# A change to a kernel

A Trainium2 kernel in raw Bass for eight cores. Each change is traced through the code before it is run; then its result is given, and at the end why.

## The inputs

From the reference program:

~~~python
D_MODEL = 1024
BATCH = 4
SEQ = 4096
DEPTH = 1
DN_HEADS = 4
DN_HEAD_K = 128
DN_HEAD_V = 128
DN_CONV = 4
DN_CHUNK = 64
DF_HEADS = 4
DF_HEAD = 64
DF_BLOCK = 128
ROPE_THETA = 500000.0
ROPE_DIM = DF_HEAD // 4
FFN_DIM = 2816
FFN_CONV = 3
EPS = 1e-6
POS_OFFSET_MAX = 1024
DN_QK = DN_HEADS * DN_HEAD_K
DN_V = DN_HEADS * DN_HEAD_V
DF_QK = 2 * DF_HEADS * DF_HEAD
DF_V = DF_HEADS * 2 * DF_HEAD
MIX_WIDTH = DN_V + DF_V
IN_SIZES = (DN_QK, DN_QK, DN_V, DN_V, DN_HEADS, DN_HEADS, DF_QK, DF_QK, DF_V)
IN_WIDTH = sum(IN_SIZES)
IN_SPLITS = tuple(sum(IN_SIZES[:i + 1]) for i in range(len(IN_SIZES) - 1))
def setup_inputs(seed: int = 0) -> dict:
    key = jax.random.key(seed)
    ks = jax.random.split(key, 24)
    f32 = jnp.float32
    L = DEPTH
    def nrm(k, shape, scale):
        return jax.random.normal(k, shape, f32) * scale
    def gain(k, n):
        return 1.0 + 0.02 * jax.random.normal(k, (L, n), f32)
    x = jax.random.normal(ks[0], (BATCH, SEQ, D_MODEL), f32)
    offset = jax.random.randint(ks[1], (BATCH, 1), 0, POS_OFFSET_MAX, dtype=jnp.int32)
    positions = offset + jnp.arange(SEQ, dtype=jnp.int32)[None, :]
    dt = jnp.exp(jax.random.uniform(ks[2], (L, DN_HEADS), f32, math.log(1e-3), math.log(1e-1)))
    dn_dt_bias = dt + jnp.log(-jnp.expm1(-dt))
    dn_a_log = jnp.log(jax.random.uniform(ks[3], (L, DN_HEADS), f32, 1.0, 16.0))
    return {
        'x': x,
        'positions': positions,
        'norm1_w': gain(ks[4], D_MODEL),
        'w_in': nrm(ks[5], (L, D_MODEL, IN_WIDTH), D_MODEL ** -0.5),
        'dn_conv_w': nrm(ks[6], (L, DN_CONV, 2 * DN_QK + DN_V), DN_CONV ** -0.5),
        'dn_a_log': dn_a_log,
        'dn_dt_bias': dn_dt_bias,
        'dn_norm_w': gain(ks[7], DN_HEAD_V),
        'df_q_norm_w': gain(ks[8], DF_HEAD),
        'df_k_norm_w': gain(ks[9], DF_HEAD),
        'df_lambda_q1': nrm(ks[10], (L, DF_HEAD), 0.1),
        'df_lambda_k1': nrm(ks[11], (L, DF_HEAD), 0.1),
        'df_lambda_q2': nrm(ks[12], (L, DF_HEAD), 0.1),
        'df_lambda_k2': nrm(ks[13], (L, DF_HEAD), 0.1),
        'df_subln_w': gain(ks[14], 2 * DF_HEAD),
        'w_out': nrm(ks[15], (L, MIX_WIDTH, D_MODEL), MIX_WIDTH ** -0.5),
        'norm2_w': gain(ks[16], D_MODEL),
        'w_up': nrm(ks[17], (L, D_MODEL, 2 * FFN_DIM), D_MODEL ** -0.5),
        'ffn_conv_w': nrm(ks[18], (L, FFN_CONV, 2 * FFN_DIM), FFN_CONV ** -0.5),
        'ffn_conv_b': nrm(ks[19], (L, 2 * FFN_DIM), 0.02),
        'w_down': nrm(ks[20], (L, FFN_DIM, D_MODEL), FFN_DIM ** -0.5),
    }
~~~

## The kernel

This version passes the check below. Parts that the changes do not touch are left out, as marked.

~~~python
import contextlib
import math
import numpy as np
import ml_dtypes
import concourse.bass as bass
import concourse.mybir as mybir
from concourse.bass_utils import run_bass_kernel_spmd
F32 = mybir.dt.float32
BF16 = mybir.dt.bfloat16
I32 = mybir.dt.int32
F32R = mybir.dt.float32r
ALU = mybir.AluOpType
# ... lines 13 to 17 left out
NOB = 17
# ... lines 19 to 24 left out
    def __init__(self, sem, events, step=1):
        self.sem = sem
        self.at = {}
# ... lines 28 to 34 left out
    def step(self, key, engine, ns, rank, after=(), banks=(), table=None, late=100):
        self.steps[key] = (engine, ns, rank, after, banks, table, late)
    def run(self):
        self.order, self.engine, self.bank, self.freed, self.end = {}, {}, {}, {}, {}
        steps = self.steps
        left, follow = {}, {}
        for key, (engine, ns, rank, after, banks, table, late) in steps.items():
# ... lines 42 to 101 left out
def build_program():
# ... lines 103 to 118 left out
    P, A, V, G, SP = nc.tensor, nc.scalar, nc.vector, nc.gpsimd, nc.sync
    es = contextlib.ExitStack()
    def sem(name):
        return es.enter_context(nc.semaphore(name))
    def tally(name, events, step=1):
        return Tally(sem(name), events, step)
    def sb(stack, name, shape, dt, side=None):
        return stack.enter_context(nc.sbuf_tensor(name, shape, dt, side=side))
    def bufs(stack, name, n, shape, dt):
        return [sb(stack, "%s_%d" % (name, i), shape, dt) for i in range(n)]
    def banks(stack, name, n, dt=F32):
        shape = [128, 512] if dt == F32 else [128, 1024]
        return [stack.enter_context(nc.psum_tensor("%s_%d" % (name, i), shape, dt)) for i in range(n)]
# ... lines 132 to 139 left out
    mixA = sb(rs_, "mixA", [128, NOB * 512], BF16, side="right")
# ... lines 141 to 147 left out
    identb = cb[:, 0:128]
# ... lines 149 to 157 left out
    ph = contextlib.ExitStack()
# ... lines 159 to 204 left out
    mixB = sb(rs_, "mixB", [128, NOB * 512], BF16, side="right")
    at = contextlib.ExitStack()
# ... lines 207 to 210 left out
    ph = contextlib.ExitStack()
# ... lines 212 to 220 left out
    sqd = bufs(ph, "sqd", 2, [128, 512], BF16)
    rsd = bufs(ph, "rsd", 2, [128, 512], F32)
    qn = bufs(ph, "qn", 2, [128, 512], BF16)
    u1 = bufs(ph, "u1", 2, [128, 512], F32)
    u2 = bufs(ph, "u2", 2, [128, 512], F32)
    df_ps = banks(ph, "dfps", 3)
    dn_nrm = banks(ph, "dfnrm", 2)
    df_rot = banks(ph, "dfrot", 2)
    df_v = banks(ph, "dfv", 1)
    ph.close()
    ph = contextlib.ExitStack()
    Wo = sb(rs_, "Wo", [128, 8 * 1024], BF16, side="right")
    NPT = 5
    PT = bufs(ph, "PT", NPT, [128, 1024], BF16)
    raw = sb(ph, "raw", [128, 1024], F32)
    hPT = sb(ph, "hPT", [128, 256], BF16)
    PaccP = bufs(ph, "PaP", 2, [128, 1024], BF16)
    PaccO = bufs(ph, "PaO", 2, [128, 1024], BF16)
    rec = sb(ph, "rec", [128, 1024], F32)
    rms = sb(ph, "rms", [128, 512], F32)
    osqd = sb(ph, "osqd", [128, 512], BF16)
    pO = wide_banks(ph, "pO", 1)[0]
    SLOT = wide_banks(ph, "slot", 3)
    ph.close()
    at.close()
# ... lines 246 to 252 stand in the diff
    Wd = sb(fh, "Wd", [128, 11 * 1024], BF16)
    ph = contextlib.ExitStack()
    w2r = sb(ph, "w2r", [128, D], F32)
    xr = bufs(ph, "xr", 3, [128, D], F32)
    hr = hts
    hsq = sb(ph, "hsq", [128, D], BF16)
# ... lines 259 to 265 stand in the diff
    wup1 = sb(ph, "wup1", [128, 11 * 2048], BF16)
    uacc = [bufs(ph, "uacc%d" % a, 2, [128, 384], F32) for a in range(3)]
    sgt = bufs(ph, "sg", 2, [128, 384], F32)
    actT = [bufs(ph, "act%d" % a, 11, [128, 384], BF16) for a in range(2)]
    up_ps = banks(ph, "upps", 6)
    dn_ps2 = banks(ph, "downps", 2)
    ph.close()
    fh.close()
    def wup(pas, i, w, k):
        if pas == 0:
            t, j, n = (wbuf, i, 9) if i < 9 else (wup0b, i - 9, 2)
        else:
            t, j, n = wup1, i, 11
        o = ((k * 2 + w) * n + j) * 128
        return t[:, o:o + 128]
    const_in = sem("const_in")
    setup = tally("setup", ["expA", "negA", "l1", "s1", "l2", "s2", "expl", "lam", "onesr", "subln"])
    pool_setup = sem("pool_setup")
    phase = sem("phase")
    KC, QC, VC, ZC = (4, 5, 6, 7), (0, 1, 2, 3), (8, 9, 10, 11), (12, 13, 14, 15)
    TTS = range(8)
    def own_tile(tt):
        return tt >= 3
    def own(c):
        return c >= OB0
    def tile_chains(tt):
# ... lines 292 to 307 left out
    for b in range(NB):
        tt = b // 4
        at = b - 6.5
        step(("xl", b), "sp", 100, at, [("xn", b - 3)], late=4500 if b >= 4 else 9000)
        step(("sq", b), "act", 1060, at, [("xl", b), ("xT", b - 2), ("xn", b - 4)])
        step(("xln", b), "act", 210, at, [("sq", b)], table="exp")
# ... lines 314 to 318 left out
    for tt in TTS:
        at = 4 * tt - 4.8
# ... lines 321 to 331 left out
        for i, cc in enumerate(chains):
            at = 4 * tt - 4.7 + 3.0 * i / len(chains)
            N = 512 - first_col(tt, cc)
            f = wide[N]
# ... lines 336 to 346 left out
            if N == 512:
# ... lines 348 to 350 left out
            step(("t0", tt, cc), "dve", 490 * f, at + 0.1, [("st", tt, cc), ("hi", tt, cc)] + acc_free)
# ... lines 352 to 358 left out
            else:
# ... lines 360 to 362 left out
                step(("nm", tt, cc), "pe", 300 * f, at + 0.2, [("q2", tt, cc)] + ([("mu",) + qks[m - 3]] if m >= 3 else []), banks=[("proj", [("ln", tt, cc)])])
                step(("ln", tt, cc), "act", 600 * f, at + 0.2, [("nm", tt, cc)] + ([("mu",) + qks[m - 3]] if m >= 3 else []), table="exp")
                step(("rx", tt, cc), "act", 630 * f, at + 0.2, [("ln", tt, cc)], table="exp")
# ... lines 366 to 369 left out
        at = 4 * tt - 2.9
# ... lines 371 to 378 left out
        at = c - 2.6
# ... lines 380 to 415 left out
        at = c - 0.3
# ... lines 417 to 433 left out
    on = {e: tally("dn_" + e, plan.order[e]) for e in ("pe", "act", "dve", "pool")}
# ... lines 435 to 456 left out
        per = 2 if own_tile(tt) else 1
# ... lines 458 to 483 left out
    rp_dve = tally("rp_dve", [e for tt in TTS for e in [("pc", tt), ("rm", tt)] + [(s, tt, t) for t in range(2) for s in ("a", "ni", "nf", "sb")]])
    rp_act = tally("rp_act", [("sin", tt, t) for tt in TTS for t in range(2)])
    ev = []
    df_walk(lambda n: ev.append(("proj", n)), lambda n: ev.append(("pn", n)), lambda b: ev.append(("v", b)), lambda n: ev.append(("pq", n)), lambda tt: None)
    df_pe = tally("df_pe", ev)
    ev = []
    df_walk(lambda n: ev.append(("sqd", n)), lambda n: ev.extend([("ln", n), ("rs", n)]), lambda b: ev.append(("v", b)), lambda n: None, lambda tt: None)
    df_act = tally("df_act", ev)
    df_dve = tally("df_dve", [e for n in range(NDF + 1) for e in ([("qn", n)] if n < NDF else []) + ([(s, n - 1) for s in ("u1", "u2", "add")] if n > 0 else [])])
# ... lines 493 to 522 left out
    at_pe = tally("at_pe", ev)
    uses = [e for e in ev if e[0] not in ("O", "hO")]
    use_n = {e: n for n, e in enumerate(uses)}
    at_act = tally("at_act", [a for e in uses for a in {"hS": [("hP",)], "S": [("P",) + e[1:]], "den": [("dl",) + e[1:], ("dr",) + e[1:]], "ms": [("ml",) + e[1:], ("mr",) + e[1:]]}[e[0]]])
# ... lines 527 to 536 left out
            if t - 2 in ms_step:
                mix(ms_step[t - 2])
    ev = []
    dve_at_walk(lambda: ev.append(("hm",)), lambda p: ev.extend(([("m", p)] if pairs[p][1] >= groups[pairs[p][0]][2] else []) + [("acc", p)]),
                lambda g: ev.append(("raw", g)), lambda g: ev.extend([("o", g), ("oc", g)]), lambda g: ev.append(("mix", g)))
    at_dve = tally("at_dve", ev)
    at_pool = tally("at_pool", [("sq", g) for g in range(NG)])
    def slot(e):
        return SLOT[use_n[e] % 3]
    def slot_free(e):
        n = use_n[e] - 3
        return at_act.at[({"hS": "hP", "S": "P", "den": "dl", "ms": "ml"}[uses[n][0]],) + uses[n][1:]] if n >= 0 else 0
    def both(t):
        return t[:, :].rearrange("p (m t) -> p m t", m=2)
    def of_group(t, g):
        return t[:, 0:16] if g == 0 else t[:, 0:1024]
    def of_map(t, g, m):
        if g == 0:
            return t[:, 0:16].rearrange("p (h m t) -> p h m t", m=2, t=2)[:, :, m, :]
        return t[:, m * 512:(m + 1) * 512].rearrange("p (b t) -> p b t", t=128)
    def of_one(t, g):
        return t[:, 0:8].rearrange("p (h t) -> p h t", t=2) if g == 0 else t[:, 0:512].rearrange("p (b t) -> p b t", t=128)
    OBS = range(NOB)
    def rows(ob):
        return slice(0, 2) if ob == 0 else slice(0, 128)
    wo_in = sem("wo_in")
# ... lines 563 to 574 stand in the diff
    wup0b_in = sem("wup0b_in")
    wd_in = sem("wd_in")
    h_in = [sem("h_in%d" % j) for j in range(3)]
    h_out = [sem("h_out%d" % j) for j in range(3)]
    DEFER = 3
    def ff_walk(up, down):
        for pas in range(2):
            for tt in range(NFT):
                for i in range(11):
                    up(pas, tt, i)
                    if i == DEFER and (tt > 0 or pas > 0):
                        down(*((pas, tt - 1) if tt > 0 else (pas - 1, NFT - 1)))
        down(1, NFT - 1)
    def ff_blocks(tt):
        return [(FT[tt][0] // 128 + j, j) for j in range(FT[tt][1] // 128)]
    def down_of(pas, tt):
        return [(pas, ob) for ob, j in ff_blocks(tt)]
    ff_pairs = [(pas, tt, i) for pas in range(2) for tt in range(NFT) for i in range(11)]
    ff_n = {e: n for n, e in enumerate(ff_pairs)}
    ff_downs = [(pas, ob) for pas in range(2) for ob in range(16)]
    ff_dn = {e: n for n, e in enumerate(ff_downs)}
    ev = []
    ff_walk(lambda pas, tt, i: ev.extend(("up", pas, tt, i, w) for w in range(2)),
            lambda pas, tt: ev.extend(("dn", pas, ob, h) for ob, j in ff_blocks(tt) for h in range(2)))
    f_pe = tally("f_pe", ev)
    f_act = tally("f_act", [e for n, p in enumerate(ff_pairs + [None]) for e in
# ... lines 601 to 610 left out
    f_dve = tally("f_dve", ev + [("res",) + e + (h,) for e in down_of(1, NFT - 1) for h in range(2)])
# ... lines 612 to 625 left out
    def pe_xT(b):
# ... lines 627 to 629 left out
        for k in range(8):
            ins = P.transpose(out=pT[:, k * 128:(k + 1) * 128], in_=xn[b % 2][:, k * 128:(k + 1) * 128], identity=identb)
        signal(ins, "xT", b)
    def pe_gb(tt):
        ps = proj_bank("gb", tt)
# ... lines 635 to 643 left out
        ps = proj_bank("pj", tt, cc)
# ... lines 645 to 656 left out
    def pe_vT(tt, cc):
# ... lines 658 to 660 left out
        for j in range(4):
            ins = P.transpose(out=pT[:, hs(j)], in_=silb[v_n[tt, cc] % 2][:, hs(j)], identity=identb)
# ... lines 663 to 673 left out
        ps = core_bank("cs", tt)
# ... lines 675 to 687 left out
    def pe_fr(c):
# ... lines 689 to 693 left out
        for h in range(4):
            ins = P.transpose(out=pT[:, hs(h)], in_=kblk[:, hs(h)], identity=identb)
        signal(ins, "fr", c)
    def pe_ro(c):
        ps = core_bank("ro", c)
        pe_bank_free("ro", c)
        P.wait_ge(*done("g", c // 4))
        P.matmul(ps[:, :], lhsT=identb, rhs=negL, start=True, stop=False)
# ... lines 702 to 705 left out
        ps, kblk = core_bank("kk", c), chunk(kTt, c)
# ... lines 707 to 712 left out
    def pe_mT(c):
        ps = core_bank("mT", c)
        pe_bank_free("mT", c)
        P.wait_ge(*done("L0", c))
        for h in range(4):
            ins = P.transpose(out=ps[:, hs(h)], in_=Lt[c % 3][:, hs(h)].bitcast(F32), identity=identf)
        signal(ins, "mT", c)
    def pe_q(c, r):
# ... lines 721 to 725 left out
        elif r == 1:
# ... lines 727 to 729 left out
        elif r <= 5:
# ... lines 731 to 746 left out
    def pe_r2(c):
        ps = core_bank("r2", c)
        pe_bank_free("r2", c)
        P.wait_ge(*done("g", c // 4))
        P.matmul(ps[:, :], lhsT=identb, rhs=negT, start=True, stop=False)
# ... lines 752 to 755 left out
        ps = core_bank("eb", c)
# ... lines 757 to 762 left out
        ps, kblk, qblk = core_bank("qk", c), chunk(kTt, c), chunk(qTt, c)
# ... lines 764 to 770 left out
        ps, kblk = core_bank("W", c), chunk(kTt, c)
# ... lines 772 to 782 left out
        ps = core_bank("V", c)
# ... lines 784 to 790 left out
        ps = core_bank("S", c)
# ... lines 792 to 798 left out
        ps = core_bank("O", c)
# ... lines 800 to 850 left out
        ps = slot(("hS",))
# ... lines 852 to 860 left out
        ps = slot(("S", p))
        if use_n["S", p] >= 3:
            P.wait_ge(at_act.sem, slot_free(("S", p)))
# ... lines 864 to 880 left out
            P.wait_ge(at_act.sem, at_act.at["P", p])
# ... lines 882 to 885 left out
        ins.then_inc(at_pe.sem, 1)
    def pe_den(g):
        ps = slot(("den", g))
        P.wait_ge(at_act.sem, slot_free(("den", g)))
        if g == 0:
            P.wait_ge(at_dve.sem, at_dve.at[("hm",)])
            for kb in range(16):
                ins = P.matmul(ps[:, 0:16], lhsT=pval[:, :], rhs=hPT[:, kb * 16:(kb + 1) * 16], start=(kb == 0), stop=(kb == 15))
        else:
            P.wait_ge(at_dve.sem, at_dve.at["acc", g_last[g]])
            for m in range(2):
                hf = slice(m * 512, (m + 1) * 512)
                P.matmul(ps[:, hf], lhsT=pval[:, :], rhs=PaccP[g % 2][:, hf], start=True, stop=False)
                ins = P.matmul(ps[:, hf], lhsT=onesb, rhs=PaccO[g % 2][:, hf], start=False, stop=True)
        ins.then_inc(at_pe.sem, 1)
    def pe_ms(g):
        n = 8 if g == 0 else 512
        P.wait_ge(at_act.sem, slot_free(("ms", g)))
        P.wait_ge(at_pool.sem, at_pool.at["sq", g])
        P.matmul(slot(("ms", g))[:, 0:n], lhsT=ones128, rhs=osqd[:, 0:n], start=True, stop=True).then_inc(at_pe.sem, 1)
    def pe_wo(ob):
        for half in range(2):
            n = 2 * ob + half
            if n >= 6:
                P.wait_ge(o_dve.sem, o_dve.at["res", (n - 6) // 2, n % 2])
            for m in range(8):
# ... lines 912 to 929 stand in the diff
            for w in range(2):
                P.wait_ge(f_dve.sem, f_dve.at[("c",) + ff_pairs[n - 3] + (0, w)])
# ... lines 932 to 938 stand in the diff
        if tt == 0:
            P.wait_ge(wd_in, 16 * 11 * (pas + 1))
        for ob, j in ff_blocks(tt):
            for half in range(2):
                if (pas, ob) != (0, 0):
                    P.wait_ge(f_dve.sem, f_dve.at["res", *ff_downs[ff_dn[pas, ob] - 1], half])
                for i in range(11):
                    ins = P.matmul(dn_ps2[half][:, :], lhsT=actT[(pas * NFT + tt) % 2][i][:, j * 128:(j + 1) * 128], rhs=Wd[:, i * 1024 + half * 512:i * 1024 + (half + 1) * 512], start=(i == 0), stop=(i == 10))
                ins.then_inc(f_pe.sem, 1)
    def pe_program():
        P.wait_ge(const_in, 48)
        pe_dn()
        phase_end(P, 1)
        df_walk(pe_df_proj, pe_df_norm, pe_df_values, pe_df_rot, lambda tt: None)
        phase_end(P, 2)
# ... lines 954 to 964 stand in the diff
    def act_sq(b):
        A.wait_ge(x_in[b % 3], 16 * (b // 3 + 1))
        if b >= 2:
            A.wait_ge(*done("xT", b - 2))
        if b >= 4:
            A.wait_ge(*done("xn", b - 4))
        signal(A.activation(out=xn[b % 2][:], in_=xt[b % 3][:], func=AF.Square, accum_out=ss[b % 4][:, 0:1]), "sq", b)
    def act_xln(b):
        A.wait_ge(*done("sq", b))
        signal(A.activation(out=ss[b % 4][:, 1:2], in_=ss[b % 4][:, 0:1], func=AF.Ln, bias=EPS, scale=1.0 / D), "xln", b)
    def act_xrs(b):
        A.wait_ge(*done("xln", b))
        signal(A.activation(out=ss[b % 4][:, 2:3], in_=ss[b % 4][:, 1:2], func=AF.Exp, scale=-0.5), "xrs", b)
    def act_xnT(b):
        tt, j = b // 4, b % 4
        A.wait_ge(*done("xT", b))
        if j == 0 and tt > 0:
            A.wait_ge(xs_out, 16 * tt)
            A.wait_ge(*done("gb", tt - 1))
            A.wait_ge(*done("pj", tt - 1, tile_chains(tt - 1)[-1]))
        signal(A.activation(out=xnT3[:, :, j * 128:(j + 1) * 128], in_=as_bf(proj_bank("xT", b)).rearrange("p (k t) -> p k t", k=8), func=AF.Copy), "xnT", b)
    def act_ge1(tt):
        s_ = small[tt % 2]
        A.wait_ge(*done("dt", tt))
        signal(A.activation(out=s_[:, 16:32], in_=s_[:, 0:16], func=AF.Exp), "ge1", tt)
    def act_gsp(tt):
        s_ = small[tt % 2]
        A.wait_ge(*done("ge1", tt))
        signal(A.activation(out=s_[:, 32:48], in_=s_[:, 16:32], func=AF.Ln, bias=1.0), "gsp", tt)
# ... lines 994 to 996 left out
        signal(A.activation(out=small[tt % 2][:, 48:64].rearrange("p (j c) -> p j c", c=4), in_=ps3[:, :, 4:8], func=AF.Exp, scale=-1.0), "ge2", tt)
# ... lines 998 to 1000 left out
        signal(A.activation(out=s_[:, 64:80], in_=s_[:, 48:64], func=AF.Ln, bias=1.0), "gbl", tt)
    def act_gbt(tt):
        A.wait_ge(*done("gbl", tt))
        signal(A.activation(out=bbuf[:, tt * 16:tt * 16 + 16], in_=small[tt % 2][:, 64:80], func=AF.Exp, scale=-1.0), "gbt", tt)
# ... lines 1005 to 1010 left out
        signal(A.activation(out=d3, in_=proj_bank("pj", tt, cc)[:, c0:512].rearrange("p (b t) -> p b t", t=128), func=AF.Silu), "zs", tt, cc)
    def act_st(tt, cc):
# ... lines 1013 to 1019 left out
        signal(A.activation(out=stg[n % 3][:, p0 + 3:515], in_=proj_bank("pj", tt, cc)[:, p0:512], func=AF.Copy), "st", tt, cc)
# ... lines 1021 to 1031 left out
    def act_ln(tt, cc):
# ... lines 1033 to 1037 left out
        signal(A.activation(out=rsb[m % 3][:, c0:512], in_=proj_bank("nm", tt, cc)[:, c0:512], func=AF.Ln, bias=EPS, scale=1.0), "ln", tt, cc)
    def act_rx(tt, cc):
        r_ = rsb[qk_n[tt, cc] % 3][:, first_col(tt, cc):512]
        A.wait_ge(*done("ln", tt, cc))
# ... lines 1042 to 1058 left out
        signal(A.activation(out=sc[tt % 2][:, 0:64], in_=core_bank("cs", tt)[:, 0:64], func=AF.Exp), "sx", tt)
    def act_sy(tt):
        A.wait_ge(*done("cs", tt))
        act_scale_free(tt)
        signal(A.activation(out=sc[tt % 2][:, 80:112], in_=core_bank("cs", tt)[:, 48:80], func=AF.Copy), "sy", tt)
# ... lines 1064 to 1077 left out
    def act_M0(c):
# ... lines 1079 to 1081 left out
        signal(A.activation(out=m_of(c), in_=heads(core_bank("mT", c)[:, :]), func=AF.Copy), "M0", c)
    def act_me(c):
        A.wait_ge(*done("q", c, 0))
        A.wait_ge(*done("R0", c))
        signal(A.activation(out=m_of(c), in_=heads(core_bank("q", c, 0)[:, :]), func=AF.Copy), "me", c)
    def act_ma(c, r):
        A.wait_ge(*done("q", c, r))
        signal(A.activation(out=m_of(c)[:, 0:2, :], in_=half(core_bank("q", c, r), 0), func=AF.Copy), "ma", c, r)
    def act_mb(c, r):
        A.wait_ge(*done("q", c, r))
        A.wait_ge(*done("rb", c, r))
        signal(A.activation(out=m_of(c)[:, 2:4, :], in_=half(core_bank("q", c, r, i=1), 0), func=AF.Copy), "mb", c, r)
    def act_le(c, r):
        A.wait_ge(*done("q", c, r))
        signal(A.activation(out=Lt[c % 3][:], in_=core_bank("q", c, r, i=2 if r < 5 else 1)[:, :], func=AF.Copy), "le", c, r)
# ... lines 1097 to 1104 left out
    def act_vn(c):
# ... lines 1106 to 1110 left out
        signal(A.activation(out=vn[c % 2][:], in_=core_bank("V", c)[:, :], func=AF.Copy), "vn", c)
    def act_Sb(c):
# ... lines 1113 to 1117 left out
        signal(A.activation(out=Sbf[c % 2][:], in_=S32[:], func=AF.Copy), "Sb", c)
# ... lines 1119 to 1122 left out
        signal(A.activation(out=osq[:], in_=core_bank("O", c)[:, :], func=AF.Square), "o2", c)
# ... lines 1124 to 1127 left out
        signal(A.activation(out=rsO[:], in_=core_bank("on", c)[:, :], func=AF.Ln, bias=EPS, scale=1.0), "ol", c)
    def act_or(c):
        A.wait_ge(*done("ol", c))
        signal(A.activation(out=rsO[:], in_=rsO[:], func=AF.Exp, scale=-0.5), "or", c)
    ACT_STEPS = {"sq": act_sq, "xln": act_xln, "xrs": act_xrs, "xnT": act_xnT, "ge1": act_ge1, "gsp": act_gsp, "ge2": act_ge2, "gbl": act_gbl, "gbt": act_gbt,
                 "zs": act_zs, "st": act_st, "si": act_si, "ln": act_ln, "rx": act_rx, "sx": act_sx, "sy": act_sy, "E1": act_E1, "M0": act_M0, "me": act_me,
# ... lines 1134 to 1141 left out
            A.wait_ge(rp_dve.sem, rp_dve.at["sb", tt, 1])
# ... lines 1143 to 1149 left out
        A.activation(out=sqd[n % 2][:, a0:512], in_=df_ps[n % 3][:, a0:512], func=AF.Square).then_inc(df_act.sem, 1)
    def act_df_norm(n):
# ... lines 1152 to 1155 left out
        A.activation(out=rsd[n % 2][:, a0:512], in_=dn_nrm[n % 2][:, a0:512], func=AF.Ln, bias=EPS, scale=1.0).then_inc(df_act.sem, 1)
        A.wait_ge(df_act.sem, df_act.at["ln", n])
        A.activation(out=rsd[n % 2][:, a0:512], in_=rsd[n % 2][:, a0:512], func=AF.Exp, scale=-0.5).then_inc(df_act.sem, 1)
    def act_df_values(b):
        A.wait_ge(df_pe.sem, df_pe.at["v", b])
        A.activation(out=Vd[:, b * 512:(b + 1) * 512], in_=df_v[0][:, :], func=AF.Copy).then_inc(df_act.sem, 1)
    def act_halo():
        A.wait_ge(at_pe.sem, at_pe.at[("hS",)])
        A.activation(out=hPT[:], in_=slot(("hS",))[:, 0:256], func=AF.Exp, scale=0.125).then_inc(at_act.sem, 1)
    def act_exp(p):
        off = pair_off(p)
        A.wait_ge(at_pe.sem, at_pe.at["S", p])
# ... lines 1168 to 1171 left out
            A.activation(out=PT[p % NPT][:], in_=slot(("S", p))[:], func=AF.Exp, scale=0.125).then_inc(at_act.sem, 1)
        else:
            A.activation(out=both(PT[p % NPT])[:, :, off:512], in_=both(slot(("S", p)))[:, :, off:512], func=AF.Exp, scale=0.125).then_inc(at_act.sem, 1)
    def act_den(g):
        A.wait_ge(at_pe.sem, at_pe.at["den", g])
        if g > 0:
            A.wait_ge(at_dve.sem, at_dve.at["o", g - 1])
        A.activation(out=of_group(rec, g), in_=of_group(slot(("den", g)), g), func=AF.Ln, bias=1e-30, scale=1.0).then_inc(at_act.sem, 1)
        A.wait_ge(at_act.sem, at_act.at["dl", g])
        A.activation(out=of_group(rec, g), in_=of_group(rec, g), func=AF.Exp, scale=-1.0).then_inc(at_act.sem, 1)
    def act_ms(g):
        n = 8 if g == 0 else 512
        A.wait_ge(at_pe.sem, at_pe.at["ms", g])
        A.activation(out=rms[:, 0:n], in_=slot(("ms", g))[:, 0:n], func=AF.Ln, bias=EPS, scale=1.0).then_inc(at_act.sem, 1)
        A.wait_ge(at_act.sem, at_act.at["ml", g])
        A.activation(out=rms[:, 0:n], in_=rms[:, 0:n], func=AF.Exp, scale=-0.5).then_inc(at_act.sem, 1)
    def act_hn(ob):
        s_ = hss[ob % 3]
        A.wait_ge(o_dve.sem, o_dve.at["res", ob, 1])
        if ob > 0:
            A.wait_ge(o_act.sem, o_act.at["sq", ob - 1])
        if ob >= 3:
            A.wait_ge(o_dve.sem, o_dve.at["hn", ob - 3])
        r = rows(ob)
        A.activation(out=hsq[r, :], in_=hr[ob % 3][r, :], func=AF.Square, accum_out=s_[r, 0:1]).then_inc(o_act.sem, 1)
        A.wait_ge(o_act.sem, o_act.at["sq", ob])
# ... lines 1198 to 1210 stand in the diff
        for w in range(2):
            c = pas * 11 + i + 22 * w
            wc = 72 + c * 3
            A.wait_ge(f_pe.sem, f_pe.at["up", pas, tt, i, w])
            if n >= 3:
                old = ff_pairs[n - 3]
                if w == 0:
                    A.wait_ge(f_act.sem, f_act.at[("sg",) + old])
                A.wait_ge(f_dve.sem, f_dve.at[("act",) + old])
            A.activation(out=uacc[n % 3][w][:, 0:N], in_=up_ps[(2 * n + w) % 6][:, 2:N + 2], func=AF.Identity, scale=pp[:, wc + 2:wc + 3], bias=pp[:, 204 + c:205 + c]).then_inc(f_act.sem, 1)
    def act_ff_gate(pas, tt, i):
        n = ff_n[pas, tt, i]
        N = FT[tt][1]
        A.wait_ge(f_dve.sem, f_dve.at["c", pas, tt, i, 0, 0])
        if n >= 2:
            A.wait_ge(f_dve.sem, f_dve.at[("act",) + ff_pairs[n - 2]])
        A.activation(out=sgt[n % 2][:, 0:N], in_=uacc[n % 3][0][:, 0:N], func=AF.Silu).then_inc(f_act.sem, 1)
    def act_program():
        A.wait_ge(pp_in, 16)
        A.activation(out=misc[:, 0:4], in_=pp[:, 248:252], func=AF.Exp).then_inc(setup.sem, 1)
        A.wait_ge(setup.sem, setup.at["s2"])
        A.activation(out=misc[:, 5:7], in_=misc[:, 5:7], func=AF.Exp).then_inc(setup.sem, 1)
        act_dn()
        phase_end(A, 1)
        df_walk(act_df_proj, act_df_norm, act_df_values, lambda n: None, act_rope)
        phase_end(A, 2)
        at_walk(act_halo, act_exp, lambda: None, lambda p: None, act_den, act_ms)
        phase_end(A, 3)
# ... lines 1239 to 1246 stand in the diff
            act_ff_up(*ff_pairs[n])
            act_ff_gate(*ff_pairs[n - 1])
        act_ff_gate(*ff_pairs[-1])
        phase_end(A, 5)
    def dve_xn(b):
        if b == 0:
            V.wait_ge(w1_in, 16)
        V.wait_ge(*done("xrs", b))
        if b >= 2:
            V.wait_ge(*done("xT", b - 2))
        signal(V.scalar_tensor_tensor(out=xn[b % 2][:], in0=xt[b % 3][:], scalar=ss[b % 4][:, 2:3], in1=w1r[:], op0=ALU.mult, op1=ALU.mult), "xn", b)
    def dve_dt(tt):
        ps3 = proj_bank("gb", tt)[:, 0:32].rearrange("p (j c) -> p j c", c=8)
        V.wait_ge(*done("gb", tt))
        if tt >= 2:
            V.wait_ge(*done("gbt", tt - 2))
            V.wait_ge(*done("g", tt - 2))
            V.wait_ge(*done("lb", tt - 2))
        signal(V.tensor_tensor(out=small[tt % 2][:, 0:16].rearrange("p (j c) -> p j c", c=4), in0=ps3[:, :, 0:4], in1=pp[:, 252:256].unsqueeze(1).broadcast_to([128, 4, 4]), op=ALU.add), "dt", tt)
    def dve_g(tt):
        V.wait_ge(*done("gsp", tt))
        signal(V.tensor_tensor(out=gbuf[:, tt * 16:tt * 16 + 16].rearrange("p (j c) -> p j c", c=4), in0=small[tt % 2][:, 32:48].rearrange("p (j c) -> p j c", c=4), in1=misc[:, 0:4].unsqueeze(1).broadcast_to([128, 4, 4]), op=ALU.mult), "g", tt)
    def dve_lb(tt):
        V.wait_ge(*done("gbl", tt))
        signal(V.tensor_scalar(out=lbuf[:, tt * 16:tt * 16 + 16], in0=small[tt % 2][:, 64:80], scalar1=-1.0, scalar2=None, op0=ALU.mult), "lb", tt)
    def dve_tap(j, tt, cc):
# ... lines 1273 to 1276 left out
        if j == 0:
# ... lines 1278 to 1282 left out
            signal(V.tensor_scalar(out=ac[:, c0:512], in0=sg[:, c0:512], scalar1=pp[:, wc:wc + 1], scalar2=None, op0=ALU.mult), "t0", tt, cc)
# ... lines 1284 to 1294 left out
        signal(V.tensor_tensor(out=d3, in0=as_bf(proj_bank("vT", tt, cc))[:, 0:512].rearrange("p (j t) -> p j t", j=4), in1=each(b4), op=ALU.mult), "vt", tt, cc)
# ... lines 1296 to 1299 left out
        signal(V.tensor_scalar(out=sc[tt % 2][:, 64:80], in0=sc[tt % 2][:, 48:64], scalar1=-1.0, scalar2=None, op0=ALU.mult), "nb", tt)
# ... lines 1301 to 1305 left out
        signal(V.tensor_tensor(out=heads(kdec[c % 3][:]), in0=heads(as_bf(core_bank("fr", c))[:, 0:512]), in1=each(scale(c, "behind", 0, 4)), op=ALU.mult), "kd", c)
# ... lines 1307 to 1311 left out
        signal(V.tensor_tensor(out=Lt[c % 3][:], in0=core_bank("kk", c)[:, :], in1=E1[c % 3][:], op=ALU.mult), "L0", c)
    def dve_le(c, r):
        V.wait_ge(*done("q", c, r))
        signal(V.tensor_copy(out=Lt[c % 3][:], in_=core_bank("q", c, r, i=1 if r == 0 else 2)[:, :]), "le", c, r)
# ... lines 1316 to 1318 left out
        signal(V.tensor_tensor(out=R, in0=half(core_bank("q", c, r, i=1), 1), in1=R, op=ALU.add), "rb", c, r)
# ... lines 1320 to 1322 left out
        signal(V.tensor_tensor(out=R, in0=half(core_bank("q", c, r), 1), in1=R, op=ALU.add), "ra", c, r)
# ... lines 1324 to 1336 left out
        signal(V.tensor_tensor(out=inT[c % 3][:], in0=core_bank("qk", c)[:, :], in1=E2[c % 2][:], op=ALU.mult), "in", c)
# ... lines 1338 to 1343 left out
        signal(V.tensor_tensor(out=qdT[c % 3][:], in0=chunk(qTt, c), in1=core_bank("eb", c)[:, :], op=ALU.mult), "qd", c)
# ... lines 1345 to 1367 left out
        signal(V.scalar_tensor_tensor(out=mixA[:, (c - OB0) * 512:(c - OB0 + 1) * 512], in0=core_bank("O", c)[:, :], scalar=pp[:, 64:65], in1=rz[:], op0=ALU.mult, op1=ALU.mult), "mix", c)
    DVE_STEPS = {"xn": dve_xn, "dt": dve_dt, "g": dve_g, "lb": dve_lb, "vt": dve_vt, "nb": dve_nb, "kd": dve_kd, "L0": dve_L0, "le": dve_le, "rb": dve_rb,
                 "ra": dve_ra, "re": dve_re, "in": dve_in, "qd": dve_qd, "X": dve_X, "Su": dve_Su, "mix": dve_mix}
    def dve_dn():
        for kind, *i in plan.order["dve"]:
            if kind in ("t0", "t1", "t2", "t3"):
# ... lines 1374 to 1379 left out
        V.tensor_copy(out=rang[:], in_=posi[:]).then_inc(dve.sem, 1)
        V.wait_ge(dve.sem, dve.at["pc", tt])
        V.tensor_scalar(out=rang[:], in0=rang[:], scalar1=pp[:, 68:69], scalar2=1.0 / TWO_PI, op0=ALU.mult, op1=ALU.mult).then_inc(dve.sem, 1)
# ... lines 1383 to 1396 left out
    def dve_df_norm(n):
# ... lines 1398 to 1400 left out
        V.wait_ge(df_act.sem, df_act.at["rs", n])
        if n >= 2:
            V.wait_ge(df_pe.sem, df_pe.at["pq", n - 2])
        V.scalar_tensor_tensor(out=qn[n % 2][:, a0:512], in0=df_ps[n % 3][:, a0:512], scalar=pp[:, wcol:wcol + 1], in1=rsd[n % 2][:, a0:512], op0=ALU.mult, op1=ALU.mult).then_inc(df_dve.sem, 1)
    def dve_df_rot(n):
# ... lines 1406 to 1410 left out
        V.tensor_tensor(out=u1[i2][:, a0:512], in0=df_rot[i2][:, a0:512], in1=Stab[tt % 2][:, a0:512], op=ALU.mult).then_inc(df_dve.sem, 1)
        V.tensor_tensor(out=u2[i2][:, a0:512], in0=qn[i2][:, a0:512], in1=Ctab[tt % 2][:, a0:512], op=ALU.mult).then_inc(df_dve.sem, 1)
        if cc >= 4:
            o_ap = kTd[:, hp * 4096 + tt * 512:hp * 4096 + (tt + 1) * 512]
        elif tt == 3:
# ... lines 1416 to 1425 left out
        V.tensor_tensor(out=o_ap, in0=u1[i2][:, a0:512], in1=u2[i2][:, a0:512], op=ALU.add).then_inc(df_dve.sem, 1)
# ... lines 1427 to 1429 left out
        V.tensor_tensor(out=diag, in0=diag, in1=maskIb[:, 126:128].unsqueeze(1).broadcast_to([128, 8, 2]), op=ALU.mult).then_inc(at_dve.sem, 1)
# ... lines 1431 to 1455 left out
        if g >= 1:
            V.wait_ge(at_dve.sem, at_dve.at["mix", g - 1])
        V.tensor_copy(out=of_group(raw, g), in_=of_group(pO, g)).then_inc(at_dve.sem, 1)
    def dve_o(g):
        V.wait_ge(at_act.sem, at_act.at["dr", g])
        V.wait_ge(at_dve.sem, at_dve.at["raw", g])
        V.tensor_tensor(out=of_group(raw, g), in0=of_group(raw, g), in1=of_group(rec, g), op=ALU.mult).then_inc(at_dve.sem, 1)
        V.wait_ge(at_dve.sem, at_dve.at["o", g])
        V.scalar_tensor_tensor(out=of_map(raw, g, 0), in0=of_map(raw, g, 1), scalar=misc[:, 4:5], in1=of_map(raw, g, 0), op0=ALU.mult, op1=ALU.add).then_inc(at_dve.sem, 1)
    def dve_close(g):
        if g == 0:
            dst = mixB[:, 0:512].rearrange("p (h t) -> p h t", t=128)[:, :, 126:128]
        else:
            hp, q0, kd = groups[g]
            b0 = 1 + q0 // 128
            dst = mixB[:, :].rearrange("p (b m t) -> p b m t", m=4, t=128)[:, b0:b0 + 4, hp, :]
        V.wait_ge(at_act.sem, at_act.at["mr", g])
        V.scalar_tensor_tensor(out=dst, in0=of_map(raw, g, 0), scalar=misc[:, 7:8], in1=of_one(rms, g), op0=ALU.mult, op1=ALU.mult).then_inc(at_dve.sem, 1)
    def dve_res(ob):
        V.wait_ge(xr_in[ob % 3], 16 * (ob // 3 + 1))
        if ob >= 4:
            V.wait_ge(hr_out[ob % 3], 16 * ((ob - 1) // 3))
        for half in range(2):
            hf = slice(half * 512, (half + 1) * 512)
            V.wait_ge(o_pe.sem, o_pe.at["mm", ob, half])
            r = rows(ob)
# ... lines 1482 to 1489 stand in the diff
        n = ff_n[pas, tt, i]
        N = FT[tt][1]
        for j in (1, 0):
            for w in range(2):
                wc = 72 + (pas * 11 + i + 22 * w) * 3
                if j == 1:
                    V.wait_ge(f_act.sem, f_act.at["ac%d" % w, pas, tt, i])
                else:
                    V.wait_ge(f_dve.sem, f_dve.at["c", pas, tt, i, 1, w])
                V.scalar_tensor_tensor(out=uacc[n % 3][w][:, 0:N], in0=up_ps[(2 * n + w) % 6][:, j:j + N], scalar=pp[:, wc + j:wc + j + 1], in1=uacc[n % 3][w][:, 0:N], op0=ALU.mult, op1=ALU.add).then_inc(f_dve.sem, 1)
    def dve_ff_act(pas, tt, i):
        n = ff_n[pas, tt, i]
        N = FT[tt][1]
        V.wait_ge(f_act.sem, f_act.at["sg", pas, tt, i])
        V.wait_ge(f_dve.sem, f_dve.at["c", pas, tt, i, 0, 1])
        if i == 0 and pas * NFT + tt >= 2:
            n2 = pas * NFT + tt - 2
            V.wait_ge(f_pe.sem, f_pe.at[last_down(n2 // NFT, n2 % NFT)])
        V.tensor_tensor(out=actT[(pas * NFT + tt) % 2][i][:, 0:N], in0=uacc[n % 3][1][:, 0:N], in1=sgt[n % 2][:, 0:N], op=ALU.mult).then_inc(f_dve.sem, 1)
    def dve_ff_down(pas, tt):
        for ob, j in ff_blocks(tt):
            n = ff_dn[pas, ob]
            V.wait_ge(h_in[n % 3], 16 * (n // 3 + 1))
            for half in range(2):
                hf = slice(half * 512, (half + 1) * 512)
                V.wait_ge(f_pe.sem, f_pe.at["dn", pas, ob, half])
                V.tensor_tensor(out=hts[n % 3][:, hf], in0=dn_ps2[half][:, :], in1=hts[n % 3][:, hf], op=ALU.add).then_inc(f_dve.sem, 1)
    def dve_program():
# ... lines 1518 to 1541 left out
        for ob in range(1, NOB):
            dve_res(ob)
            dve_hn(ob - 1)
        dve_hn(NOB - 1)
# ... lines 1546 to 1648 left out
        pool_wup(wbuf, 0, 9, 0, wup_in[0])
        for g in range(NG):
            pool_sq(g)
        phase_end(G, 3)
        pool_wup(wup0b, 9, 2, 0, wup0b_in)
        pool_wd(0)
        phase_end(G, 4)
        pool_wup(wup1, 0, 11, 1, wup_in[1])
        G.wait_ge(f_pe.sem, f_pe.at[last_down(0, NFT - 1)])
        pool_wd(1)
        phase_end(G, 5)
    def sp_ff_load(n):
        pas, ob = ff_downs[n]
        if n >= 3:
            SP.wait_ge(h_out[n % 3], 16 * (n // 3))
        if pas == 1:
            SP.wait_ge(h_out[ff_dn[0, ob] % 3], 16 * (ff_dn[0, ob] // 3 + 1))
        SP.dma_start(out=hts[n % 3][:], in_=out_d[ob * 128:(ob + 1) * 128, :]).then_inc(h_in[n % 3], 16)
    def sp_ff_store(n):
        pas, ob = ff_downs[n]
        SP.wait_ge(f_dve.sem, f_dve.at["res", pas, ob, 1])
        SP.dma_start(out=out_d[ob * 128:(ob + 1) * 128, :], in_=hts[n % 3][:]).then_inc(h_out[n % 3], 16)
    def sp_load(b):
        if b >= 3:
            SP.wait_ge(*done("xn", b - 3))
        SP.dma_start(out=xt[b % 3][:], in_=xl[b * 128:(b + 1) * 128, :]).then_inc(x_in[b % 3], 16)
# ... lines 1675 to 1680 stand in the diff
    def sp_program():
        sp_load(0)
        SP.dma_start(out=pp[:], in_=pp_d[:, :]).then_inc(pp_in, 16)
        SP.dma_start(out=w1r[:], in_=nw_d[0:1, :].partition_broadcast(128)).then_inc(w1_in, 16)
        SP.dma_start(out=cb[:], in_=cb_d[:, :]).then_inc(const_in, 16)
        sp_load(1)
        sp_load(2)
        SP.dma_start(out=cf[:], in_=cf_d[:, :]).then_inc(const_in, 16)
        SP.dma_start(out=pval[:], in_=pval_d[:, :]).then_inc(const_in, 16)
        for kind, *i in plan.order["sp"]:
            if kind == "xl" and i[0] >= 3:
                sp_load(*i)
            elif kind == "xs":
                sp_keep(*i)
        SP.wait_ge(xs_out, 16 * 8)
        SP.wait_ge(*done(*LAST_PJ))
        SP.dma_start(out=xs[0][:], in_=xs_d[0]).then_inc(xs_in[0], 16)
        phase_end(SP, 1)
        for tt in TTS:
            if tt > 0:
                SP.wait_ge(rp_dve.sem, rp_dve.at["pc", tt - 1])
            SP.dma_start(out=posi[:], in_=posl[0:1, tt * 512:(tt + 1) * 512].partition_broadcast(128)).then_inc(pos_in, 16)
            if tt >= 2:
                SP.wait_ge(df_pe.sem, max(df_pe.at["proj", df_last[tt - 2]], df_pe.at["v", 4 * (tt - 2) + 3]))
            if tt > 0:
                SP.dma_start(out=xs[tt % 2][:], in_=xs_d[tt]).then_inc(xs_in[tt % 2], 16)
        phase_end(SP, 2)
        phase_end(SP, 3)
        SP.dma_start(out=w2r[:], in_=nw_d[1:2, :].partition_broadcast(128)).then_inc(w2_in, 16)
        for ob in OBS:
            if ob >= 3:
                SP.wait_ge(o_dve.sem, o_dve.at["res", ob - 3, 1])
            t0 = OB0 * 128 + 126 if ob == 0 else (OB0 + ob) * 128
# ... lines 1714 to 1721 stand in the diff
        ND = len(ff_downs)
        for n in range(3):
            sp_ff_load(n)
        for n in range(ND):
            sp_ff_store(n)
            if n + 3 < ND:
                sp_ff_load(n + 3)
        for r in range(3):
            SP.wait_ge(h_out[r], 16 * len([n for n in range(ND) if n % 3 == r]))
        phase_end(SP, 5)
    pe_program()
    act_program()
    dve_program()
    pool_program()
    sp_program()
    es.close()
    return nc
def _consts():
    p = np.arange(128)
    ident = np.eye(128, dtype=np.float32)
    tri = (p[:, None] <= p[None, :]).astype(np.float32)
    below = (p[:, None] > p[None, :]).astype(np.float32)
    cf = np.concatenate([ident, tri, np.ones((128, 128), np.float32), -tri, below], axis=1)
    neg_l = np.tile(np.where(p[None, :] < p[:, None], 0.0, -1e30).astype(np.float32), (1, 4))
    neg_t = np.tile(np.where(p[None, :] >= p[:, None], 0.0, -1e30).astype(np.float32), (1, 4))
# ... lines 1747 to 1823 left out
~~~

## The check

Each version is built for the chip and then run in the instruction-level simulator with its race detector on. The run must end, and the outputs must be finite and agree with the reference within bounds. A version can fail by a data race, a semaphore race, a deadlock, NaN or inf, wrong values, a read of memory that it has not written, or a refusal by the build. The simulator fills memory that was never written with NaN and refuses most reads of bytes that still belong to an earlier tile. The race detector takes semaphore waits and drains, with what follows from them, as order. Queue order serves between TensorE's matmuls and transposes, except in the row-tile case below; on another engine it does not order a compute instruction's write after an earlier compute instruction's read, whatever the distance. It also counts as data races, when nothing orders them, two engines on one PSUM bank and 32-partition quadrant, reads included; two matmuls from different row tiles of one tiling mode into one bank and quadrant; and two Pool instructions in which different Q7 cores both read or both write the same 16 partitions, the cores being counted from each operand's start partition. A wait on an engine's compute instruction covers its earlier compute instructions. Most reads of SBUF or PSUM bytes last written under another tensor's name are refused, padding included.

## Change 1, to the kernel above

~~~diff
--- before.py
+++ after.py
@@ -246,7 +246,9 @@
     FT = [(0, 384), (384, 384), (768, 384), (1152, 384), (1536, 384), (1920, 128)]
     NFT = len(FT)
     fh = contextlib.ExitStack()
-    hnT = sb(fh, "hnT", [128, 8 * 2050], BF16)
+    HT0 = 16
+    HTW = HT0 + 2048
+    hnT = sb(fh, "hnT", [128, 8 * HTW], BF16)
     hnT3 = hnT[:, :].rearrange("p (k t) -> p k t", k=8)
     hts = bufs(fh, "ht", 3, [128, D], F32)
     wup0b = sb(fh, "wup0b", [128, 2 * 2048], BF16)
@@ -259,7 +261,7 @@
     hn = bufs(ph, "hn", 2, [128, D], BF16)
     hss = bufs(ph, "hss", 3, [128, 4], F32)
     wo_ps = banks(ph, "wops", 6)
-    wo_pb = banks(ph, "wopb", 2, BF16)
+    wo_pb = banks(ph, "wopb", 1, BF16)
     ph.close()
     rs_.close()
     ph = contextlib.ExitStack()
@@ -563,12 +565,10 @@
     w2_in = sem("w2_in")
     xr_in = [sem("xr_in%d" % i) for i in range(3)]
     hr_out = [sem("hr_out%d" % i) for i in range(3)]
-    o_pe_ev = [("mm", 0, 0), ("mm", 0, 1)]
-    for ob in range(1, NOB):
-        o_pe_ev += [("mm", ob, 0), ("mm", ob, 1), ("hT", ob - 1)]
-    o_pe = tally("o_pe", o_pe_ev + [("hT", NOB - 1)])
+    o_pe = tally("o_pe", [e for ob in range(NOB) for e in [("mm", ob, 0), ("mm", ob, 1)] + ([("hT", 0)] if ob == 2 else [])])
+    hT_in = [sem("hT_in%d" % i) for i in range(2)]
     o_act = tally("o_act", [e for ob in range(NOB + 1) for e in
-                            ([(s, ob) for s in ("sq", "ln", "rs")] if ob < NOB else []) + ([("hnT", ob - 1)] if ob > 0 else [])])
+                            ([(s, ob) for s in ("sq", "ln", "rs")] if ob < NOB else []) + ([("hnT", 0)] if ob == 2 else [])])
     o_dve = tally("o_dve", [e for ob in range(NOB + 1) for e in
                             ([("res", ob, 0), ("res", ob, 1)] if ob < NOB else []) + ([("hn", ob - 1)] if ob > 0 else [])])
     wup_in = [sem("wup_in%d" % pas) for pas in range(2)]
@@ -912,18 +912,19 @@
                 mix = mixA if m < 4 else mixB
                 ins = P.matmul(wo_ps[n % 6][rows(ob), :], lhsT=mix[:, (ob * 4 + m % 4) * 128 + (126 if ob == 0 else 0):(ob * 4 + m % 4 + 1) * 128], rhs=Wo[:, m * 1024 + half * 512:m * 1024 + (half + 1) * 512], start=(m == 0), stop=(m == 7))
             ins.then_inc(o_pe.sem, 1)
-    def pe_hT(ob):
-        P.wait_ge(o_dve.sem, o_dve.at["hn", ob])
-        if ob >= 2:
-            P.wait_ge(o_act.sem, o_act.at["hnT", ob - 2])
+    def pe_hT():
+        P.wait_ge(o_dve.sem, o_dve.at["hn", 0])
         for k in range(8):
-            ins = P.transpose(out=wo_pb[ob % 2][:, k * 128:k * 128 + rows(ob).stop], in_=hn[ob % 2][rows(ob), k * 128:(k + 1) * 128], identity=identb[rows(ob), rows(ob)])
+            ins = P.transpose(out=wo_pb[0][:, k * 128:k * 128 + 2], in_=hn[0][rows(0), k * 128:(k + 1) * 128], identity=identb[rows(0), rows(0)])
         ins.then_inc(o_pe.sem, 1)
     def pe_ff_up(pas, tt, i):
         t0, N = FT[tt]
         n = ff_n[pas, tt, i]
         if (tt, i) == (0, 0):
             P.wait_ge(wup_in[pas], 16 * 16)
+            if pas == 0:
+                P.wait_ge(hT_in[0], 16 * 8)
+                P.wait_ge(hT_in[1], 16 * 8)
         if (pas, tt, i) == (0, 0, 9):
             P.wait_ge(wup0b_in, 16 * 16)
         if n >= 3:
@@ -932,7 +933,7 @@
         for w in range(2):
             ps = up_ps[(2 * n + w) % 6]
             for k in range(8):
-                ins = P.matmul(ps[:, 0:N + 2], lhsT=wup(pas, i, w, k), rhs=hnT[:, k * 2050 + t0:k * 2050 + t0 + N + 2], start=(k == 0), stop=(k == 7))
+                ins = P.matmul(ps[:, 0:N + 2], lhsT=wup(pas, i, w, k), rhs=hnT[:, k * HTW + HT0 - 2 + t0:k * HTW + HT0 + t0 + N], start=(k == 0), stop=(k == 7))
             ins.then_inc(f_pe.sem, 1)
     def pe_ff_down(pas, tt):
         P.wait_ge(f_dve.sem, f_dve.at["act", pas, tt, 10])
@@ -954,11 +955,10 @@
         at_walk(pe_halo_score, pe_score, pe_halo_value, pe_value, pe_den, pe_ms)
         phase_end(P, 3)
         P.wait_ge(wo_in, 16 * 8)
-        pe_wo(0)
-        for ob in range(1, NOB):
+        for ob in range(NOB):
             pe_wo(ob)
-            pe_hT(ob - 1)
-        pe_hT(NOB - 1)
+            if ob == 2:
+                pe_hT()
         phase_end(P, 4)
         ff_walk(pe_ff_up, pe_ff_down)
         phase_end(P, 5)
@@ -1198,13 +1198,9 @@
         A.activation(out=s_[r, 1:2], in_=s_[r, 0:1], func=AF.Ln, bias=EPS, scale=1.0 / D).then_inc(o_act.sem, 1)
         A.wait_ge(o_act.sem, o_act.at["ln", ob])
         A.activation(out=s_[r, 2:3], in_=s_[r, 1:2], func=AF.Exp, scale=-0.5).then_inc(o_act.sem, 1)
-    def act_hnT(ob):
-        A.wait_ge(o_pe.sem, o_pe.at["hT", ob])
-        pT3 = wo_pb[ob % 2][:, :].rearrange("p (k t) -> p k t", k=8)
-        if ob == 0:
-            A.activation(out=hnT3[:, :, 0:2], in_=pT3[:, :, 0:2], func=AF.Copy).then_inc(o_act.sem, 1)
-        else:
-            A.activation(out=hnT3[:, :, 2 + (ob - 1) * 128:2 + ob * 128], in_=pT3, func=AF.Copy).then_inc(o_act.sem, 1)
+    def act_hnT():
+        A.wait_ge(o_pe.sem, o_pe.at["hT", 0])
+        A.activation(out=hnT3[:, :, HT0 - 2:HT0], in_=wo_pb[0][:, :].rearrange("p (k t) -> p k t", k=8)[:, :, 0:2], func=AF.Copy).then_inc(o_act.sem, 1)
     def act_ff_up(pas, tt, i):
         t0, N = FT[tt]
         n = ff_n[pas, tt, i]
@@ -1239,8 +1235,8 @@
         for ob in range(NOB + 1):
             if ob < NOB:
                 act_hn(ob)
-            if ob > 0:
-                act_hnT(ob - 1)
+            if ob == 2:
+                act_hnT()
         phase_end(A, 4)
         act_ff_up(*ff_pairs[0])
         for n in range(1, len(ff_pairs)):
@@ -1482,8 +1478,10 @@
             V.tensor_tensor(out=hr[ob % 3][r, hf], in0=wo_ps[(2 * ob + half) % 6][r, :], in1=xr[ob % 3][r, hf], op=ALU.add).then_inc(o_dve.sem, 1)
     def dve_hn(ob):
         V.wait_ge(o_act.sem, o_act.at["rs", ob])
-        if ob >= 2:
-            V.wait_ge(o_pe.sem, o_pe.at["hT", ob - 2])
+        if ob == 2:
+            V.wait_ge(o_pe.sem, o_pe.at["hT", 0])
+        elif ob > 2:
+            V.wait_ge(hT_in[ob % 2], 16 * ((ob - 1) // 2))
         r = rows(ob)
         V.scalar_tensor_tensor(out=hn[ob % 2][r, :], in0=hr[ob % 3][r, :], scalar=hss[ob % 3][r, 2:3], in1=w2r[r, :], op0=ALU.mult, op1=ALU.mult).then_inc(o_dve.sem, 1)
     def dve_ff_up(pas, tt, i):
@@ -1675,6 +1673,9 @@
     def sp_keep(tt):
         SP.wait_ge(*done("xnT", 4 * tt + 3))
         SP.dma_start(out=xs_d[tt], in_=xnT[:]).then_inc(xs_out, 16)
+    def sp_hT(ob):
+        SP.wait_ge(o_dve.sem, o_dve.at["hn", ob])
+        SP.dma_start(out=hnT3[:, :, HT0 + (ob - 1) * 128:HT0 + ob * 128], in_=hn[ob % 2][:], transpose=True).then_inc(hT_in[ob % 2], 16)
     def sp_keep_h(ob):
         SP.wait_ge(o_dve.sem, o_dve.at["res", ob, 1])
         SP.dma_start(out=out_d[(ob - 1) * 128:ob * 128, :], in_=hr[ob % 3][:]).then_inc(hr_out[ob % 3], 16)
@@ -1714,8 +1715,10 @@
             SP.dma_start(out=xr[ob % 3][rows(ob), :], in_=xl[t0:(OB0 + ob + 1) * 128, :]).then_inc(xr_in[ob % 3], 16)
             if ob >= 3:
                 sp_keep_h(ob - 2)
-        sp_keep_h(NOB - 2)
-        sp_keep_h(NOB - 1)
+                sp_hT(ob - 2)
+        for ob in (NOB - 2, NOB - 1):
+            sp_keep_h(ob)
+            sp_hT(ob)
         phase_end(SP, 4)
         for r in range(3):
             SP.wait_ge(hr_out[r], 16 * len([ob for ob in range(1, NOB) if ob % 3 == r]))
~~~

### Trace

1. Hunks in order.
- Allocation: `hnT` grows from 8*2050 to 8*2064 bf16 columns (HT0=16, HTW=2064).
- `wo_pb` goes from two PSUM banks to one.
- `o_pe` and `o_act` keep a single `("hT", 0)` and `("hnT", 0)`, both placed at ob == 2. Two new semaphores `hT_in[0..1]` appear.
- `pe_hT` transposes only the two halo rows into `wo_pb[0]`.
- `pe_ff_up` waits for both `hT_in` at 128 in pass 0. Its matmul reads `hnT` at k*HTW+14+t0.
- `pe_program` and `act_program` call the halo step once, at ob == 2. `act_hnT` writes columns 14:16.
- `dve_hn` frees `hn[ob%2]` through `hT` (ob 2) or `hT_in` (ob > 2).
- `sp_hT` is new: an SP DMA transpose from `hn[ob%2]` to `hnT3[:, :, 16+(ob-1)*128 : 16+ob*128]`. The SP loop calls it after each `sp_keep_h`.

2. Space. `hnT` grows by 8*14*2 = 224 bytes per partition, which is small. PSUM use in this phase is 6+1 = 7 banks. Nothing is tight.

3. Columns. Blocks ob = 1..16 write columns 16..2063. The halo write covers 14:16. Tile t0 reads 14+t0 to 16+t0+N: first tile 14..399, middle tile (768) 782..1167, last tile (1920, N=128) 1934..2063. Columns 0:14 are never written and never read. Every byte read has a writer under the name `hnT`.

4. Is the transpose operand legal? The Trainium skill's DMA page asks for HWDGE, an SBUF destination, a 2-byte dtype, partitions in multiples of 16 and 32-byte alignment. SP is HWDGE, the dtype is bf16 and there are 128 partitions. The start is byte 32+256*(ob-1), and the k step is 4128 = 32*129 bytes, so alignment holds if `hnT` itself is aligned. A [128,1024] source to a [128,8,128] destination is the natural blockwise form. The Trainium skill does not say how the builder takes that shape, so a refusal stays only possible. All transposes are on SP, one stream, so the warning about two transposing streams does not apply to the printed code.

5. Tallies. `o_pe` order is mm 0, mm 1, mm 2, hT 0, mm 3, and so on, matching `pe_wo(ob)` followed by `pe_hT()` at ob 2. `o_act` lists sq, ln, rs of 2 and then hnT 0, matching the ACT loop. The counts agree.

6. `hT_in` counts. Odd blocks 1,3,..,15 give eight increments of 16, and even blocks 2,..,16 give eight. `dve_hn(3)` waits `hT_in[1]` >= 16 (block 1), `dve_hn(4)` waits `hT_in[0]` >= 16 (block 2), `dve_hn(9)` waits 64 (blocks 1,3,5,7), and `dve_hn(16)` waits 112 (blocks 2..14). Can two DMAs on one semaphore mix? Block 4's transpose follows hn(4), which waited for block 2's full 16, so only one is in flight per semaphore.

7. Could this deadlock? SP at iteration ob waits hn(ob-2). That follows res(ob-1) on DVE, whose `xr` load was issued at iteration ob-1. hn(2) needs hT 0, which needs wo(2) and hn(0); hn(0) needs only res(1) before it. ACT's `act_hnT` sits after `act_hn(2)`, and res(2) follows hn(0) without needing ACT's later work. `pe_wo(3)` comes after hT and needs res(0,0). The chain moves.

8. Removed waits. The old `pe_hT` calls waited for hn, and those issued before mm(ob) also ordered res(ob), which overwrites `hr[ob%3]`, after hn(ob-3) read it. DVE queue order does not serve for that. Is it still ordered? res(3) waits mm(3), issued after `pe_hT` waited hn(0). res(4) waits `xr_in[1]` >= 32; that load is issued at SP iteration 4, after `sp_hT(1)` in iteration 3 waited hn(1). In general xr(ob) follows the wait for hn(ob-3), so the order survives through SP. ACT's reuse of `hss` still waits hn(ob-3).

9. End of phase 4: who waits for the last transposes? The tail issues `sp_hT(15)` and `sp_hT(16)`, then `phase_end(SP, 4)`. Waits on `hT_in` reach at most 112 on `hT_in[0]` (block 14) and 112 on `hT_in[1]` (`dve_hn(15)`, block 13). The 128s are waited only by PE in `pe_ff_up(0,0,0)`, after `phase_end(P, 4)`. The body of `phase_end` is left out, but it takes only an engine and a number, and it predates `hT_in`, so it cannot wait on that semaphore. The existing code also waits for `hr_out` after `phase_end(SP, 4)`, consistent with DMAs crossing that boundary. A drain of SP would not show that the data had moved, since a DMA's completion is its full semaphore count.

10. Does that matter for the bytes being read? `hn` lives in `ph`, which closes, and a new `ph` opens with `wup1`. From the common base after `fh`: w2r 0..4096, xr 4096..16384, hsq 16384..18432, hn 18432..22528. `wup1` is 11*2048*2 = 45056 bytes from the same base, so it covers both `hn` tiles. Closing `rs_` frees only the right side.

11. Who writes `wup1`, and when? Pool runs `phase_end(G, 4)` and then `pool_wup(wup1, 0, 11, 1, wup_in[1])`: 16 DMAs, each 11*128*2 = 2816 bytes per partition. Bytes 18432..22528 fall in chunks 6 and 7. The body of `pool_wup` is left out, but the diff does not change it, so it cannot name `hT_in`. Pool waits `f_pe` only afterwards, for `pool_wd(1)`. PE's wait on 128 therefore lies on another engine, with nothing leading from it to these writes.

12. So the reads of `hn[1]` (block 15) and `hn[0]` (block 16) by the transposing DMAs are unordered with Pool's writes into the same bytes. In the old version PE read `hn` and finished before its `phase_end`; moving the read to a DMA removed that cover. The store from `hr` is not hit the same way, because `hts` is in `fh` and SP waits `hr_out` before reloading it.

13. Weighing. Counts, columns and the phase's inner order hold. The missing completion wait before `wup1` reuses `hn` is present on every schedule. A build refusal of the transpose shape would come earlier but rests on nothing printed. Forecast: a data race on SBUF between the last `sp_hT` reads and the `wup1` load.

Verdict before the run: it fails with a data race (chance of passing: 12 in 100).

### Result

The version failed with a data race.

~~~text
RaceCondition: Single-core race (core 0)
WRITE(wup1) without proper synchronization with prior op READ(hn_0) that updates hT_in0 to 128, but this WRITE only waited on hT_in0 >= 112. Both are SDMA packets (numbered per (queue, engine) ring, over the whole run, in the order their producers registered them): prior is packets on HWDGE queue of SP (qSPDynamicHW) engines 0,1,2,3,4,5,6,7,8,9,10,11,12,13,14,15 (#110 on engine 0); current is packets on SWDGE queue 0 (qPoolDynamic) engines 0,1,2,3,4,5,6,7,8,9,10,11,12,13,14,15 (#121 on engine 0): different DMA queues, and nothing but a waited semaphore orders packets across queues. Remedy: wai [cut]
Prior Instruction I-30165 :  SP DmaTransposeAnt out=[dt.bfloat16@hnT_set+1936:[[16512, 128], [2064, 8], [1, 128]]] in=[dt.bfloat16@hn_0_set:[[1024, 128], [1, 1024]]] tile_src_rows=16 tile_src_cols=128  update:S[hT_in0]+=16
Current Instruction I-29927 :  PL DMACopy out=[dt.bfloat16@wup1_set+8448:[[22528, 128], [1, 1408]]] in=[dt.float32@w_up_set+2164096:[[5632, 128], [1, 1408]]] queue=qPoolDynamic mode=Copy oob_is_err=True cce_op=AluOpType.bypass single_packet=False ant_dge_precooked=False  update:S[wup_in1]+=16
~~~

## Trying a fix

Steps 9 to 12 found this: the prior read is block 16's transpose of `hn_0`, bringing `hT_in0` to 128; `wup1` chunk 6 (offset 8448) follows only 112. Pool must wait for both final 128s; waiting there relies on no left-out `phase_end` line. The message's remedy is cut.

~~~diff
--- before.py
+++ after.py
@@ -1652,4 +1652,6 @@
         pool_wd(0)
         phase_end(G, 4)
+        for s_ in hT_in:
+            G.wait_ge(s_, 16 * 8)
         pool_wup(wup1, 0, 11, 1, wup_in[1])
         G.wait_ge(f_pe.sem, f_pe.at[last_down(0, NFT - 1)])
~~~

Eight transposes per semaphore give 128, so both waits are reachable and cover every read of `hn_0` and `hn_1` before any `wup1` packet is issued. No transpose depends on this Pool load, so no cycle arises, and space is unchanged. The remaining risk is a fault the first race hid, such as wrong values from the blockwise transpose; the message shows the expected shapes, so this weighs little. Chance of passing: 89 in 100.

The patched version passed the check.

The run confirms that Pool's two waits for 128 close the reported race and that no other fault shows in the check; the patched version was not run on a chip. No run tested the `hT_in[1]` wait alone. The patch cures the fault and keeps the DMA transposes. It orders slightly more than it must: all 16 chunks of `wup1` wait, though of them only chunks 6 and 7 touch `hn`. The same waits on SP before `phase_end(SP, 4)` would likely do as well, if `phase_end`, whose lines are left out, makes Pool wait for SP there.

## Why change 1 failed

The rule that decides the case is on the Trainium skill's DMA page: a DMA's completion semaphore shows it finished only at its full count; and here, across two queues, nothing else orders block 16's read of `hn_0` before Pool's write. Before the change PE read `hn`, and that read was ordered before the reuse, as the passing check of the old version shows; the lines of `phase_end` that would show how are left out. The change made it a DMA's read and left the wait for its last count on PE alone.

By the same page a chip is exposed too: the weights can land in `hn` before it is read and spoil `hnT` (not run).

The trace in hindsight. The forecast of a data race was right, and steps 9 to 12 decided it. One slip: step 7 says "hn(0) needs only res(1) before it", but `dve_hn` also waits `o_act.at["rs", ob]`, so ACT's `rs` of block 0 is needed; no deadlock follows. Step 9 inferred that `phase_end`, left out, does not wait for `hT_in`, since it predates that semaphore; the message bears this out. Step 12 also blames block 15 in `hn[1]`; the message names only `hn_0`, whose bytes are the only ones of `hn` that chunk 6 reaches. By the layout in step 10 chunk 7 reaches `hn[1]`, so that half is likely, and the patched version waits for both. The builder's acceptance of the transpose, open in step 4, is settled: the instruction is `DmaTransposeAnt`.

To carry over. When an engine's read of a buffer becomes a DMA's read, find the wait for that DMA's full semaphore count and check that it comes before the bytes are reused, on a path that reaches the engine issuing the reuse. Without a waited semaphore, nothing orders another queue's packets after the read, and a DMA's packets may be spread over several engines.
